# A change to a kernel

A Trainium2 kernel in raw Bass. Each change is traced through the code before it is run; then its result is given, and at the end why.

## The inputs

From the reference program:

~~~python
D_MODEL = 1024
BATCH = 1
SEQ = 512
DEPTH = 2
RG_WIDTH = 1024
RG_BLOCKS = 16
RG_BLOCK_DIM = RG_WIDTH // RG_BLOCKS
CONV_WIDTH = 4
RG_C = 8.0
SB_HEADS = 8
SB_HEAD_DIM = 64
SB_WIDTH = SB_HEADS * SB_HEAD_DIM
FOX_HEADS = 8
FOX_HEAD_DIM = 64
FOX_WIDTH = FOX_HEADS * FOX_HEAD_DIM
N_BRANCHES = 3
D_FF = 2816
Q_BLOCK = 128
N_SUBLAYERS = 3
EPS = 1e-6
IN_SIZES = (RG_WIDTH, RG_WIDTH, 3 * SB_WIDTH, 3 * FOX_WIDTH, FOX_HEADS, N_BRANCHES * D_MODEL)
N_IN = sum(IN_SIZES)
kernel_name = "hybrid_rglru_stickbreak_fox_macaron_adaln"
_drawn_inputs = setup_inputs
def setup_inputs(seed: int = 0) -> dict:
    key = jax.random.key(seed)
    ks = jax.random.split(key, 32)
    f32 = jnp.float32
    L, D = DEPTH, D_MODEL
    def nrm(k, shape, fan_in, mult=1.0):
        return jax.random.normal(k, shape, f32) * (mult * fan_in ** -0.5)
    def gain(k, shape):
        return 1.0 + 0.01 * jax.random.normal(k, shape, f32)
    def small(k, shape):
        return 0.01 * jax.random.normal(k, shape, f32)
    a_c = jax.random.uniform(ks[12], (L, RG_WIDTH), f32, 0.9, 0.999)
    a = a_c ** (1.0 / RG_C)
    rg_lam = jnp.log(a) - jnp.log1p(-a)
    return {
        "x": jax.random.normal(ks[0], (BATCH, SEQ, D), f32),
        "c": jax.random.normal(ks[1], (BATCH, D), f32),
        "ffn1_norm": gain(ks[2], (L, D)),
        "ffn1_w1": nrm(ks[3], (L, D, D_FF), D),
        "ffn1_w3": nrm(ks[4], (L, D, D_FF), D),
        "ffn1_w2": nrm(ks[5], (L, D_FF, D), D_FF),
        "mix_norm": gain(ks[6], (L, D)),
        "w_in": nrm(ks[7], (L, D, N_IN), D),
        "conv_w": nrm(ks[8], (L, CONV_WIDTH, RG_WIDTH), CONV_WIDTH),
        "conv_b": small(ks[9], (L, RG_WIDTH)),
        "rg_wa": nrm(ks[10], (L, RG_BLOCKS, RG_BLOCK_DIM, RG_BLOCK_DIM), RG_BLOCK_DIM),
        "rg_ba": small(ks[11], (L, RG_WIDTH)),
        "rg_wx": nrm(ks[13], (L, RG_BLOCKS, RG_BLOCK_DIM, RG_BLOCK_DIM), RG_BLOCK_DIM),
        "rg_bx": small(ks[14], (L, RG_WIDTH)),
        "rg_lam": rg_lam,
        "fox_bf": jax.random.uniform(ks[15], (L, FOX_HEADS), f32, 2.0, 5.0),
        "merge_b": small(ks[16], (L, N_BRANCHES * D)),
        "w_rg": nrm(ks[17], (L, RG_WIDTH, D), RG_WIDTH),
        "w_sb": nrm(ks[18], (L, SB_WIDTH, D), SB_WIDTH),
        "w_fox": nrm(ks[19], (L, FOX_WIDTH, D), FOX_WIDTH),
        "w_o": nrm(ks[20], (L, D, D), D),
        "ffn2_norm": gain(ks[21], (L, D)),
        "ffn2_w1": nrm(ks[22], (L, D, D_FF), D),
        "ffn2_w3": nrm(ks[23], (L, D, D_FF), D),
        "ffn2_w2": nrm(ks[24], (L, D_FF, D), D_FF),
        "ada_w": nrm(ks[25], (L, D, N_SUBLAYERS * 3 * D), D, 0.1),
        "ada_b": small(ks[26], (L, N_SUBLAYERS * 3 * D)),
        "final_norm": gain(ks[27], (D,)),
        "final_ada_w": nrm(ks[28], (D, 2 * D), D, 0.1),
        "final_ada_b": small(ks[29], (2 * D,)),
    }
def setup_inputs(seed=0):
    import zlib
    import numpy as np
    out = dict(_drawn_inputs(seed))
    spreads = {}
    factors = {'ffn1_norm': 8.0,
     'mix_norm': 7.141,
     'rg_ba': 40.046,
     'rg_bx': 32.16,
     'merge_b': 25.251,
     'ffn2_norm': 27.759,
     'final_norm': 39.027,
     'final_ada_b': 4.052,
     'conv_b': 5.665}
    for name, (base, spread) in spreads.items():
        noise = np.random.default_rng([zlib.crc32(name.encode()), seed]).standard_normal(out[name].shape)
        drawn = base * np.exp(spread * noise) if base else spread * noise
        out[name] = __import__('jax').numpy.asarray(drawn.astype(out[name].dtype))
    for name, factor in factors.items():
        out[name] = (out[name] * factor).astype(out[name].dtype)
    return out
~~~

## The kernel

This version passes the check below. Parts that the changes do not touch are left out, as marked.

~~~python
from contextlib import ExitStack
import concourse.bass as bass
from concourse import mybir
F32 = mybir.dt.float32
F32R = mybir.dt.float32r
ALU = mybir.AluOpType
ACT = mybir.ActivationFunctionType
AX = mybir.AxisListType
P = 128
D = 1024
T = 512
DEPTH = 2
DFF = 2816
KD = D // P
KF = DFF // P
UB = 8
HEADS = 8
PAIRS = HEADS
HD = 64
TT = T // P
EPS = 1e-6
HALF = (slice(0, T // 2), slice(T // 2, T))
NEG = -(2.0 ** 100)
FFN_UNITS = 2 * KF + KF * KD // UB
U_FFN = (0, FFN_UNITS + 88)
U_RG = FFN_UNITS
U_QKV = U_RG + 2 * KD
U_MERGE = U_QKV + 3 * PAIRS
U_WO = U_MERGE + 5 * KD
UNITS = 2 * FFN_UNITS + 88
AHEAD = 3
RAW, RING = 2, 4
assert UNITS % RING == 0 and U_WO + KD == U_FFN[1]
V_NORM1, V_NORM2, V_NORM3 = 0, 8, 16
V_ADAB = 24
V_CONVW = 96
V_CONVB, V_BA, V_BX, V_LAM = 128, 136, 144, 152
V_MERGEB = 160
V_FOXB = 184
NV = 185
SB_AT = [(0, 0), (1, 0), (2, 0), (1, 384)]
FX_AT = [(1, 384), (2, 0), (1, 0), (0, 0)]
CHUNK = [(0, 512), (512, 512), (1024, 256)]
NS = 1280
INSIDE = [n for n in range(KD) if (n + 1) * KF % UB]
TILE_ENDS = len(INSIDE)
QUAD = 32
G0 = 2
class Signal:
    def __init__(self, sem, per_layer, before=0):
        self.sem, self.per_layer, self.before = sem, per_layer, before
    def at(self, l, k):
        assert k + self.before > 0
        return l * self.per_layer + k + self.before
def trunk(nc, w_units, ada_w, vecs, wf, wab, c_rows, x_in, out):
    with ExitStack() as ctx:
        def sb(name, shape, dt=F32):
            return ctx.enter_context(nc.sbuf_tensor(name, shape, dt))
        def sig(name, per_layer=0, before=0):
            return Signal(ctx.enter_context(nc.semaphore(name)), per_layer, before)
        x = sb("x", [P, KD, T])
        h_hi = sb("h_hi", [P, KD, T], F32R)
        h_lo = sb("h_lo", [P, KD, T], F32R)
# ... lines 64 to 78 left out
        one_col = sb("one_col", [P, 1])
# ... lines 80 to 91 left out
        ARENA = 110720
        sb("arena", [P, ARENA // 4])
        def at(name, offset, shape, dt=F32):
            size = 4
            for s in shape[1:]:
                size *= s
            assert offset + size <= ARENA, (name, offset + size)
            return nc.alloc_sbuf_tensor_at(name, shape, dt, offset=base + offset)
# ... lines 100 to 128 left out
        e_f = [at(f"e_f{i}", 81920 + 10240 * i, [P, NS]) for i in range(2)]
        e_lo = [at(f"e_lo{i}", 81920 + 10240 * i, [P, NS], F32R) for i in range(2)]
        e_hi = [at(f"e_hi{i}", 87040 + 10240 * i, [P, NS], F32R) for i in range(2)]
# ... lines 132 to 140 left out
        bank = [ctx.enter_context(nc.psum_tensor(f"bank{i}", [P, T], F32)) for i in range(8)]
        BS = 6
# ... lines 143 to 212 left out
        kl = sig("kl", PAIRS)
        vt_ready = sig("vt_ready", PAIRS)
        vt_done = sig("vt_done", PAIRS)
        vh = sig("vh", PAIRS)
        vl = sig("vl", PAIRS)
        v_zero = sig("v_zero", 2)
        z_done = sig("z_done", 3 * 2 * PAIRS)
        abs_ready = sig("abs_ready", 3 * HEADS)
        exp_ready = sig("exp_ready", HEADS)
        lnp_ready = sig("lnp_ready", HEADS)
        sp_ready = sig("sp_ready", 3 * HEADS)
        sph = sig("sph", HEADS)
        spl = sig("spl", HEADS)
        suf_done = sig("suf_done", 3 * 2 * PAIRS)
        w_ready = sig("w_ready", 3 * HEADS)
        eh = sig("eh", HEADS)
        el = sig("el", HEADS)
        max_ready = sig("max_ready", TT * HEADS)
        p_ready = sig("p_ready", TT * HEADS)
        rs_ready = sig("rs_ready", HEADS)
        pn_ready = sig("pn_ready", TT * HEADS)
        ph = sig("ph", 3 * HEADS)
# ... lines 235 to 245 left out
            def load_unit(l, u, idx=None):
                sp.wait_ge(unit_lo.sem, unit_lo.at(l, u - RAW + 1))
                idx = l * UNITS + u if idx is None else idx
                sp.dma_start(raw[u % RAW][:, :, :], w_units[idx]).then_inc(raw_loaded[u % RAW].sem, 16)
            def load_ada(l, a):
                sp.wait_ge(ada_done.sem, ada_done.at(l, a - 1))
                sp.dma_start(ada[a % 2][:, :], ada_w[l * 72 + a + 16]).then_inc(ada_loaded[a % 2].sem, 16)
# ... lines 253 to 290 left out
        def _(gp):
            def const(i, fn):
                if i:
                    gp.wait_ge(consts.sem, i)
                fn().then_inc(consts.sem, 1)
# ... lines 296 to 306 left out
            def lo(l, u):
                gp.wait_ge(unit_hi.sem, unit_hi.at(l, u + 1))
                s = u % RING
                nc.gpsimd.tensor_tensor(w_lo[s][:, :, :], raw[u % RAW][:, :, :], w_hi[s][:, :, :].bitcast(F32),
                                        ALU.subtract).then_inc(unit_lo.sem, 1)
            def wab_lo_part(l, c):
                gp.wait_ge(wabh.sem, wabh.at(l, c + 1))
                nc.gpsimd.tensor_tensor(wab_lo[c % 2][:, :, :], wab_raw[:, c, :, :],
                                        wab_hi[c % 2][:, :, :].bitcast(F32), ALU.subtract).then_inc(wabl.sem, 1)
            with gp.Fori(0, DEPTH) as l:
                for u in range(UNITS):
# ... lines 318 to 323 left out
        def _(act):
            A = nc.scalar.activation
            def tick(l, u):
                n = u + AHEAD
                slot = n % RAW
                act.wait_ge(raw_loaded[slot].sem, raw_loaded[slot].at(l, 16 * (n // RAW + 1)))
                if n >= RING:
                    act.wait_ge(unit_done.sem, unit_done.at(l, n - RING + 1))
                A(w_hi[n % RING][:, :, :], raw[slot][:, :, :], ACT.Copy).then_inc(unit_hi.sem, 1)
            def square(l, m, n, cols=slice(0, T)):
                if n >= 3:
                    act.wait_ge(sqsum_ready.sem, sqsum_ready.at(l, 8 * m + n - 2))
                A((tmp[n % 2] if n else sqsum)[:, cols], x[:, n, cols], ACT.Square).then_inc(sq_ready.sem, 1)
            def norm(l, m, h):
                act.wait_ge(sumsq.sem, sumsq.at(l, 2 * m + h + 1))
                A(rstd[:, HALF[h]], bank[BS][:, HALF[h]], ACT.Ln, bias=eps_col[:, 0:1], scale=1.0 / D)\
                    .then_inc(ln_ready.sem, 1)
                act.wait_ge(ln_ready.sem, ln_ready.at(l, 2 * m + h + 1))
                A(rstd[:, HALF[h]], rstd[:, HALF[h]], ACT.Exp, scale=-0.5).then_inc(rstd_ready.sem, 1)
# ... lines 343 to 389 left out
            def g_round(l, s, f):
                act.wait_ge(g_ready.sem, g_ready.at(l, s * KF + f + 1))
                A(g_hi[:, f, :], tmp[2 + f % 2][:, :], ACT.Copy).then_inc(gh_ready.sem, 1)
            def rg_1(l, c):
                u = U_RG + 2 * c
                if c % 2:
                    tick(l, u)
                act.wait_ge(unit_done.sem, unit_done.at(l, u + 1))
                if c >= 2:
                    act.wait_ge(ix_ready.sem, ix_ready.at(l, c - 1))
                A(xa[c % 2][:, :], bank[2 * (c % 2)][:, :], ACT.Identity, bias=vec[:, V_CONVB + c:V_CONVB + c + 1],
                  scale=vec[:, V_CONVW + 24 + c:V_CONVW + 25 + c]).then_inc(xa0_ready.sem, 1)
                if c == 0:
                    act.wait_ge(wab_loaded.sem, wab_loaded.at(l, 16))
                if c >= 2:
                    act.wait_ge(gates_done.sem, gates_done.at(l, c - 1))
                A(wab_hi[c % 2][:, :, :], wab_raw[:, c, :, :], ACT.Copy).then_inc(wabh.sem, 1)
                tick(l, u + 1)
                act.wait_ge(unit_done.sem, unit_done.at(l, u + 2))
                if c >= 4:
                    act.wait_ge(yal.sem, yal.at(l, c - 3))
                A(gel[c % 4][:, :], bank[2 * (c % 2) + 1][:, :], ACT.Gelu_apprx_tanh).then_inc(gelu_ready.sem, 1)
            def rg_2(l, c0, nxt):
                both = (c0, c0 + 1)
                tick(l, U_RG + 2 * c0 + 4)
                nc.scalar.preload_act_table_set("sigmoid_and_others")
                for c in both:
                    s, b = c % 2, 4 + 2 * (c % 2)
                    act.wait_ge(gates_done.sem, gates_done.at(l, c + 1))
                    if c >= 2:
                        act.wait_ge(scan_ready.sem, scan_ready.at(l, c - 1))
                    A(gr[s][:, :], bank[b][:, :], ACT.Sigmoid, bias=vec[:, V_BA + c:V_BA + c + 1])\
                        .then_inc(r_ready.sem, 1)
                    A(gi[s][:, :], bank[b + 1][:, :], ACT.Sigmoid, bias=vec[:, V_BX + c:V_BX + c + 1])\
                        .then_inc(i_ready.sem, 1)
                for c in both:
                    if c == 0:
                        act.wait_ge(sp_set.sem, sp_set.at(l, 2))
                    act.wait_ge(r_ready.sem, r_ready.at(l, c + 1))
                    if c >= 2:
                        act.wait_ge(ya_ready.sem, ya_ready.at(l, c - 1))
                    A(gt[c % 2][:, :], gr[c % 2][:, :], ACT.Tanh, scale=pos_sp[:, c:c + 1]).then_inc(t_ready.sem, 1)
                nc.scalar.preload_act_table_set("natural_log_exp_and_others")
                for c in both:
                    act.wait_ge(t_ready.sem, t_ready.at(l, c + 1))
                    A(gr[c % 2][:, :], gr[c % 2][:, :], ACT.Exp, scale=neg_sp[:, c:c + 1]).then_inc(a_ready.sem, 1)
                if c0 == 0:
                    act.wait_ge(fx_step.sem, fx_step.at(l, 1))
                    A(fx_b[:, :], fx_a[:, :], ACT.Abs).then_inc(fx_act.sem, 1)
                    act.wait_ge(fx_act.sem, fx_act.at(l, 1))
                    A(fx_b[:, :], fx_b[:, :], ACT.Exp, scale=-1.0).then_inc(fx_act.sem, 1)
                    act.wait_ge(fx_act.sem, fx_act.at(l, 2))
                    A(fx_b[:, :], fx_b[:, :], ACT.Ln, bias=one_col[0:HEADS, 0:1]).then_inc(fx_act.sem, 1)
                nc.scalar.preload_act_table_set("sqrt_and_others")
                for c in both:
                    act.wait_ge(s_ready.sem, s_ready.at(l, c + 1))
                    A(gt[c % 2][:, :], gt[c % 2][:, :], ACT.Sqrt).then_inc(sqrt_ready.sem, 1)
                nc.scalar.preload_act_table_set(nxt)
            def q_round(l, p):
                u = U_QKV + 3 * p
                if p:
                    tick(l, u)
                act.wait_ge(unit_done.sem, unit_done.at(l, u + 1))
                if p:
                    act.wait_ge(z_done.sem, z_done.at(l, 6 * p))
                A(q_hi[:, :], bank[QKV_BANK(p, 0)][:, :], ACT.Copy, scale=HD ** -0.5).then_inc(qh.sem, 1)
            def k_round(l, p):
                u = U_QKV + 3 * p + 1
                tick(l, u)
                act.wait_ge(unit_done.sem, unit_done.at(l, u + 1))
                A(k_hi[:, :], bank[QKV_BANK(p, 1)][:, :], ACT.Copy).then_inc(kh.sem, 1)
            def v_copy(l, p):
                u = U_QKV + 3 * p + 2
                tick(l, u)
                act.wait_ge(unit_done.sem, unit_done.at(l, u + 1))
                if p:
                    act.wait_ge(vt_done.sem, vt_done.at(l, p))
                A(vt[:, :], bank[QKV_BANK(p, 2)][:, :], ACT.Copy).then_inc(vt_ready.sem, 1)
            def v_round(l, p):
                act.wait_ge(vt_done.sem, vt_done.at(l, p + 1))
                if p:
                    act.wait_ge(pv_head.sem, pv_head.at(l, 2 * p))
                if p == 0:
                    act.wait_ge(v_zero.sem, v_zero.at(l, 1))
                src = bank[7][:, :].rearrange("p (j e d) -> p j e d", j=TT, e=2)
                for e in range(2):
                    i = A(v_hi[:, :, e * (P + HD):e * (P + HD) + HD], src[:, :, e, :], ACT.Copy)
                i.then_inc(vh.sem, 1)
            def sb_1(l, p, e):
                n = 2 * p + e
                if n >= 2:
                    act.wait_ge(pv_head.sem, pv_head.at(l, n - 1))
                for c, (o, w) in enumerate(CHUNK):
                    act.wait_ge(z_done.sem, z_done.at(l, 3 * n + c + 1))
                    A(e_f[e][:, o:o + w], bank[ZB[e][c]][:, 0:w], ACT.Abs).then_inc(abs_ready.sem, 1)
                act.wait_ge(abs_ready.sem, abs_ready.at(l, 3 * n + 3))
                A(e_f[e][:, :], e_f[e][:, :], ACT.Exp, scale=-1.0).then_inc(exp_ready.sem, 1)
                act.wait_ge(exp_ready.sem, exp_ready.at(l, n + 1))
                A(e_f[e][:, :], e_f[e][:, :], ACT.Ln, bias=one_col[:, 0:1]).then_inc(lnp_ready.sem, 1)
            def sb_2(l, p, e):
                n = 2 * p + e
                for c, (o, w) in enumerate(CHUNK):
                    act.wait_ge(suf_done.sem, suf_done.at(l, 3 * n + 3))
                    A(e_f[e][:, o:o + w], bank[ZB[e][c]][:, 0:w], ACT.Exp).then_inc(w_ready.sem, 1)
            def fx_1(l, p, e):
                n = 2 * (p - 4) + e
                act.wait_ge(max_ready.sem, max_ready.at(l, TT * n + TT))
                for i in range(TT):
                    b, o = FX_AT[i]
                    A(e_f[e][:, 512 * b + o:512 * b + o + P * (i + 1)], bank[ZB[e][b]][:, o:o + P * (i + 1)], ACT.Exp,
                      bias=negmax[:, e, i:i + 1], accum_out=psums[:, e, i:i + 1]).then_inc(p_ready.sem, 1)
            def fx_2(l, p, e):
                n = 2 * (p - 4) + e
                act.wait_ge(suf_done.sem, suf_done.at(l, 6 * p + 3 * e + 3))
                for c, (o, w) in enumerate(CHUNK):
                    A(e_hi[e][:, o:o + w], bank[ZB[e][c]][:, 0:w], ACT.Copy).then_inc(ph.sem, 1)
            def y_round(l, p):
                act.wait_ge(pv_head.sem, pv_head.at(l, 2 * p + 2))
                if p == 0:
                    act.wait_ge(yal.sem, yal.at(l, KD))
                A(yb_hi[:, p, :], bank[7][:, :], ACT.Copy).then_inc(ybh.sem, 1)
            def merge(l, n):
                u = U_MERGE + 5 * n
                for g in range(3):
# ... lines 514 to 517 left out
                    A(sg[g][:, :], bank[g][:, :], ACT.Sigmoid,
                      bias=vec[:, V_MERGEB + 8 * g + n:V_MERGEB + 8 * g + n + 1]).then_inc(sg_ready.sem, 1)
                tick(l, u + 3)
                tick(l, u + 4)
# ... lines 522 to 603 left out
            for h in range(2):
                if h:
                    norm(DEPTH, -1, 1)
                for k in range(KD):
                    act.wait_ge(xr_ready.sem, xr_ready.at(DEPTH, 8 * h + k + 1))
                    t = fin[k // 2][:, k % 2, HALF[h]]
                    A(t, t, ACT.Identity, bias=mod[:, k:k + 1], scale=nscale[:, 0, k:k + 1]).then_inc(fin_ready.sem, 1)
        @block.vector
        def _(dve):
            V = nc.vector
            def ada_tile(l, a):
                col = (a + 16) % 72
                dve.wait_ge(ada_loaded[a % 2].sem, ada_loaded[a % 2].at(l, 16 * (a // 2 + 1)))
                V.tensor_tensor_reduce(ada[a % 2][:, :], ada[a % 2][:, :], c_act[:, :], 1.0, 0.0, ALU.mult, ALU.add,
                                       mod[:, col:col + 1]).then_inc(ada_done.sem, 1)
            def mod_bias(l, a1, c0, c1):
                dve.wait_ge(ada_done.sem, ada_done.at(l, a1))
                V.tensor_tensor(mod[:, c0:c1], mod[:, c0:c1], vec[:, V_ADAB + c0:V_ADAB + c1],
                                ALU.add).then_inc(mod_set.sem, 1)
            def scale_col(l, k, vnorm, group):
                dve.wait_ge(mod_set.sem, mod_set.at(l, k))
                V.scalar_tensor_tensor(out=nscale[:, group, :], in0=mod[:, 24 * group + 8:24 * group + 16], scalar=1.0,
                                       in1=vec[:, vnorm:vnorm + 8], op0=ALU.add,
                                       op1=ALU.mult).then_inc(nscale_set.sem, 1)
            def gate_col(l, s, group, half):
                V.tensor_scalar(gatec[:, :], mod[:, 24 * group + 16:24 * group + 24], 1.0, half, ALU.add,
                                ALU.mult).then_inc(gate_set.sem, 1)
                dve.wait_ge(gate_set.sem, gate_set.at(l, s + 1))
            def square_add(l, m, n, cols=slice(0, T), h=0):
                if n == 0:
                    return
                dve.wait_ge(sq_ready.sem, sq_ready.at(l, 9 * m + n + h + 1))
                if n > 1:
                    dve.wait_ge(sqsum_ready.sem, sqsum_ready.at(l, 8 * m + n + h - 1))
                V.tensor_tensor(sqsum[:, cols], sqsum[:, cols], tmp[n % 2][:, cols],
                                ALU.add).then_inc(sqsum_ready.sem, 1)
            def h_tiles(l, m, h):
                dve.wait_ge(rstd_ready.sem, rstd_ready.at(l, 2 * m + h + 1))
                j0 = 16 * (m + 1) + 8 * h
                def rest(k):
                    dve.wait_ge(hf_ready.sem, hf_ready.at(l, j0 + k + 1))
                    V.tensor_tensor(h_lo[:, k, HALF[h]], tmp[2 + k % 2][:, HALF[h]],
                                    h_hi[:, k, HALF[h]].bitcast(F32), ALU.subtract).then_inc(hl_ready.sem, 1)
                for k in range(KD):
                    if k >= 2:
# ... lines 649 to 653 left out
                rest(KD - 1)
            def x_add(bnk, n, cols=slice(0, T)):
                V.scalar_tensor_tensor(out=x[:, n, cols], in0=bnk[:, cols], scalar=gatec[:, n:n + 1], in1=x[:, n, cols],
                                       op0=ALU.mult, op1=ALU.add).then_inc(x_ready.sem, 1)
            def ffn(l, s):
                u0 = U_FFN[s]
                tiles = (lambda u: [u] if u < 56 else []) if s == 0 else (
                    lambda u: [56 + u - 6] if 6 <= u < 22 else [])
                def gl(f):
                    dve.wait_ge(gh_ready.sem, gh_ready.at(l, s * KF + f + 1))
                    V.tensor_tensor(g_lo[:, f, :], tmp[2 + f % 2][:, :], g_hi[:, f, :].bitcast(F32),
                                    ALU.subtract).then_inc(gl_ready.sem, 1)
                for f in range(KF):
                    for u in (2 * f, 2 * f + 1):
# ... lines 668 to 709 left out
            def rg_1(l, c):
                s = c % 2
                dve.wait_ge(xa0_ready.sem, xa0_ready.at(l, c + 1))
                for j in range(3):
                    if j:
                        dve.wait_ge(conv.sem, conv.at(l, 3 * c + j))
                    V.scalar_tensor_tensor(out=xa[s][:, 3 - j:T], in0=bank[2 * s][:, 0:T - 3 + j],
                                           scalar=vec[:, V_CONVW + 8 * j + c:V_CONVW + 8 * j + c + 1],
                                           in1=xa[s][:, 3 - j:T], op0=ALU.mult, op1=ALU.add).then_inc(conv.sem, 1)
                dve.wait_ge(conv.sem, conv.at(l, 3 * c + 3))
                if c >= 2:
                    dve.wait_ge(gates_done.sem, gates_done.at(l, c - 1))
                V.tensor_copy(xa_hi[s][:, :], xa[s][:, :]).then_inc(xah.sem, 1)
                dve.wait_ge(xah.sem, xah.at(l, c + 1))
                V.tensor_tensor(xa_lo[s][:, :], xa[s][:, :], xa_hi[s][:, :].bitcast(F32),
                                ALU.subtract).then_inc(xal.sem, 1)
            def rg_2(l, c0):
                both = (c0, c0 + 1)
                for c in both:
                    dve.wait_ge(i_ready.sem, i_ready.at(l, c + 1))
                    V.tensor_tensor(gi[c % 2][:, :], gi[c % 2][:, :], xa[c % 2][:, :], ALU.mult)\
                        .then_inc(ix_ready.sem, 1)
                for c in both:
                    s = c % 2
                    dve.wait_ge(a_ready.sem, a_ready.at(l, c + 1))
                    V.tensor_tensor(asq[s][:, :], gr[s][:, :], gr[s][:, :], ALU.mult).then_inc(asq_ready.sem, 1)
                    dve.wait_ge(asq_ready.sem, asq_ready.at(l, c + 1))
                    V.scalar_tensor_tensor(out=gt[s][:, :], in0=asq[s][:, :], scalar=1.0, in1=gt[s][:, :], op0=ALU.add,
                                           op1=ALU.mult).then_inc(s_ready.sem, 1)
                for c in both:
                    s, g = c % 2, c % 4
                    dve.wait_ge(ix_ready.sem, ix_ready.at(l, c + 1))
                    dve.wait_ge(sqrt_ready.sem, sqrt_ready.at(l, c + 1))
                    V.tensor_tensor(gi[s][:, :], gt[s][:, :], gi[s][:, :], ALU.mult).then_inc(u_ready.sem, 1)
                    dve.wait_ge(u_ready.sem, u_ready.at(l, c + 1))
                    V.tensor_tensor_scan(gt[s][:, :], gr[s][:, :], gi[s][:, :], 0.0, ALU.mult, ALU.add)\
                        .then_inc(scan_ready.sem, 1)
                    dve.wait_ge(scan_ready.sem, scan_ready.at(l, c + 1))
                    dve.wait_ge(gelu_ready.sem, gelu_ready.at(l, c + 1))
                    V.tensor_tensor(gel[g][:, :], gel[g][:, :], gt[s][:, :], ALU.mult).then_inc(ya_ready.sem, 1)
                    dve.wait_ge(ya_ready.sem, ya_ready.at(l, c + 1))
                    V.tensor_copy(ya_hi[:, c, :], gel[g][:, :]).then_inc(yah.sem, 1)
                    dve.wait_ge(yah.sem, yah.at(l, c + 1))
                    V.tensor_tensor(ya_lo[:, c, :], gel[g][:, :], ya_hi[:, c, :].bitcast(F32),
                                    ALU.subtract).then_inc(yal.sem, 1)
            def softplus_lambda(l):
                n = [0]
                def step(i):
                    i.then_inc(sp_step.sem, 1)
                    n[0] += 1
                    dve.wait_ge(sp_step.sem, sp_step.at(l, n[0]))
# ... lines 761 to 776 left out
                V.scalar_tensor_tensor(out=spc[:, 0, :], in0=spc[:, 4, :], scalar=2.0, in1=spc[:, 5, :],
                                       op0=ALU.mult, op1=ALU.add).then_inc(sp_exp.sem, 1)
                dve.wait_ge(sp_exp.sem, sp_exp.at(l, 2))
                V.tensor_scalar(neg_sp[:, :], spc[:, 0, :], -8.0, None, ALU.mult).then_inc(sp_set.sem, 1)
                V.tensor_scalar(pos_sp[:, :], spc[:, 0, :], 8.0, None, ALU.mult).then_inc(sp_set.sem, 1)
            def forget_1(l):
                dve.wait_ge(foxf_done.sem, foxf_done.at(l, 1))
                b = vec[0:HEADS, V_FOXB:V_FOXB + 1]
                V.tensor_scalar(fx_a[:, :], bank[7][0:HEADS, :], b, None, ALU.add).then_inc(fx_step.sem, 1)
            def forget_2(l):
                dve.wait_ge(fx_act.sem, fx_act.at(l, 1))
                V.memset(decay[:, :].bitcast(F32), 0.0).then_inc(nch.sem, 1)
                V.tensor_scalar(fx_a[:, :], fx_a[:, :], -1.0, 0.0, ALU.mult, ALU.max).then_inc(fx_step.sem, 1)
                dve.wait_ge(fx_step.sem, fx_step.at(l, 2))
                dve.wait_ge(fx_act.sem, fx_act.at(l, 3))
                V.tensor_tensor_scan(fx_c[:, :], fx_a[:, :], fx_b[:, :], 0.0, ALU.add, ALU.add)\
                    .then_inc(fx_step.sem, 1)
                dve.wait_ge(fx_step.sem, fx_step.at(l, 3))
                dve.wait_ge(nch.sem, nch.at(l, 1))
                V.tensor_copy(decay[0:HEADS, :], fx_c[:, :]).then_inc(nch.sem, 1)
                dve.wait_ge(nch.sem, nch.at(l, 2))
                V.tensor_tensor(decay[QUAD:QUAD + HEADS, :], fx_c[:, :], decay[0:HEADS, :].bitcast(F32),
                                ALU.subtract).then_inc(ncl.sem, 1)
            def q_rest(l, p):
                dve.wait_ge(qh.sem, qh.at(l, p + 1))
                V.scalar_tensor_tensor(out=q_lo[:, :], in0=bank[QKV_BANK(p, 0)][:, :], scalar=HD ** -0.5,
                                       in1=q_hi[:, :].bitcast(F32), op0=ALU.mult,
                                       op1=ALU.subtract).then_inc(ql.sem, 1)
            def k_rest(l, p):
                dve.wait_ge(kh.sem, kh.at(l, p + 1))
                V.tensor_tensor(k_lo[:, :], bank[QKV_BANK(p, 1)][:, :], k_hi[:, :].bitcast(F32),
                                ALU.subtract).then_inc(kl.sem, 1)
            def v_rest(l, p):
                if p == 0:
                    dve.wait_ge(v_zero.sem, v_zero.at(l, 2))
                dve.wait_ge(vh.sem, vh.at(l, p + 1))
                src = bank[7][:, :].rearrange("p (j e d) -> p j e d", j=TT, e=2)
                for e in range(2):
                    o = e * (P + HD)
                    i = V.tensor_tensor(v_lo[:, :, o:o + HD], src[:, :, e, :], v_hi[:, :, o:o + HD].bitcast(F32),
                                        ALU.subtract)
                i.then_inc(vl.sem, 1)
            def sb_softplus(l, p, e):
                n = 2 * p + e
                dve.wait_ge(lnp_ready.sem, lnp_ready.at(l, n + 1))
                for c, (o, w) in enumerate(CHUNK):
                    V.scalar_tensor_tensor(out=e_f[e][:, o:o + w], in0=bank[ZB[e][c]][:, 0:w], scalar=0.0,
                                           in1=e_f[e][:, o:o + w], op0=ALU.max,
                                           op1=ALU.add).then_inc(sp_ready.sem, 1)
                dve.wait_ge(sp_ready.sem, sp_ready.at(l, 3 * n + 3))
                V.tensor_copy(e_hi[e][:, :], e_f[e][:, :]).then_inc(sph.sem, 1)
                dve.wait_ge(sph.sem, sph.at(l, n + 1))
                V.tensor_tensor(e_lo[e][:, :], e_f[e][:, :], e_hi[e][:, :].bitcast(F32),
                                ALU.subtract).then_inc(spl.sem, 1)
            def sb_split(l, p, e):
                n = 2 * p + e
                dve.wait_ge(w_ready.sem, w_ready.at(l, 3 * n + 3))
                V.tensor_copy(e_hi[e][:, :], e_f[e][:, :]).then_inc(eh.sem, 1)
                dve.wait_ge(eh.sem, eh.at(l, n + 1))
                V.tensor_tensor(e_lo[e][:, :], e_f[e][:, :], e_hi[e][:, :].bitcast(F32),
                                ALU.subtract).then_inc(el.sem, 1)
            def fx_max(l, p, e):
                n = 2 * (p - 4) + e
                dve.wait_ge(pv_head.sem, pv_head.at(l, 2 * p + e - 1))
                dve.wait_ge(z_done.sem, z_done.at(l, 6 * p + 3 * e + 3))
                for i in range(TT):
                    b, o = FX_AT[i]
                    V.tensor_reduce(negmax[:, e, i:i + 1], bank[ZB[e][b]][:, o:o + P * (i + 1)], AX.X, ALU.max,
                                    negate=True).then_inc(max_ready.sem, 1)
            def fx_norm(l, p, e):
                n = 2 * (p - 4) + e
                dve.wait_ge(p_ready.sem, p_ready.at(l, TT * n + TT))
                V.reciprocal(rsums[:, e, :], psums[:, e, :]).then_inc(rs_ready.sem, 1)
                dve.wait_ge(rs_ready.sem, rs_ready.at(l, n + 1))
                for i in range(TT):
                    b, o = FX_AT[i]
                    t = e_f[e][:, 512 * b + o:512 * b + o + P * (i + 1)]
                    V.tensor_scalar(t, t, rsums[:, e, i:i + 1], None, ALU.mult).then_inc(pn_ready.sem, 1)
            def fx_split(l, p, e):
                n = 2 * (p - 4) + e
                for c, (o, w) in enumerate(CHUNK):
                    dve.wait_ge(ph.sem, ph.at(l, 3 * n + c + 1))
                    V.tensor_tensor(e_lo[e][:, o:o + w], bank[ZB[e][c]][:, 0:w], e_hi[e][:, o:o + w].bitcast(F32),
                                    ALU.subtract).then_inc(pl.sem, 1)
            def y_rest(l, p):
                dve.wait_ge(ybh.sem, ybh.at(l, p + 1))
                V.tensor_tensor(yb_lo[:, p, :], bank[7][:, :], yb_hi[:, p, :].bitcast(F32),
                                ALU.subtract).then_inc(ybl.sem, 1)
            def merge(l, n):
                u = U_MERGE + 5 * n
                m0 = 5 * n
# ... lines 868 to 875 left out
                dve.wait_ge(mx_step.sem, mx_step.at(l, m0 + 2))
                V.tensor_tensor(mx[:, :], mx[:, :], sg[1][:, :], ALU.add).then_inc(mx_step.sem, 1)
                dve.wait_ge(mx_step.sem, mx_step.at(l, m0 + 4))
                V.tensor_tensor(mx[:, :], mx[:, :], sg[2][:, :], ALU.add).then_inc(mx_step.sem, 1)
                dve.wait_ge(mxh.sem, mxh.at(l, n + 1))
                V.tensor_tensor(mx_lo[:, n, :], mx[:, :], mx_hi[:, n, :].bitcast(F32),
                                ALU.subtract).then_inc(mxl.sem, 1)
            V.memset(eps_col[:, :], EPS).then_inc(consts_v.sem, 1)
            V.memset(one_col[:, :], 1.0).then_inc(consts_v.sem, 1)
            dve.wait_ge(silu_c.sem, 1)
            dve.wait_ge(vec_loaded.sem, 16)
            def ada_tile_0(a):
                g, i = divmod(a, G0)
                dve.wait_ge(ada0_loaded[g].sem, 16)
                V.tensor_tensor_reduce(ada0[g][:, i, :], ada0[g][:, i, :], c_act[:, :], 1.0, 0.0, ALU.mult, ALU.add,
                                       mod[:, a:a + 1]).then_inc(ada_done.sem, 1)
# ... lines 892 to 901 left out
            with dve.Fori(0, DEPTH) as l:
# ... lines 903 to 907 left out
                dve.wait_ge(wfh.sem, wfh.at(l, 1))
                V.tensor_tensor(wf_lo[:, :, :], wf_raw[:, :, :], wf_hi[:, :, :].bitcast(F32),
                                ALU.subtract).then_inc(wfl.sem, 1)
                softplus_lambda(l)
                for c in range(0, KD, 2):
                    rg_1(l, c)
                    rg_1(l, c + 1)
                    if c == 0:
                        forget_1(l)
                    rg_2(l, c)
                    if c == 0:
                        forget_2(l)
                q_rest(l, 0)
                k_rest(l, 0)
                V.memset(v_hi[:, :, :].bitcast(F32), 0.0).then_inc(v_zero.sem, 1)
                V.memset(v_lo[:, :, :].bitcast(F32), 0.0).then_inc(v_zero.sem, 1)
                for p in range(PAIRS):
                    if p < 4:
                        v_rest(l, p)
                        sb_softplus(l, p, 0)
                        sb_softplus(l, p, 1)
# ... lines 929 to 963 left out
        def _(pe):
            def mm3(o, wh, wl, xh, xl, start, stop):
                nc.tensor.matmul(o, wh, xh, start=start, stop=False, skip_group_check=True)
                nc.tensor.matmul(o, wh, xl, start=False, stop=False, skip_group_check=True)
                return nc.tensor.matmul(o, wl, xh, start=False, stop=stop, skip_group_check=True)
            def unit(l, u, bnk, hi, lo):
                s = u % RING
                pe.wait_ge(unit_lo.sem, unit_lo.at(l, u + 1))
                for k in range(KD):
                    i = mm3(bnk, w_hi[s][:, k, :], w_lo[s][:, k, :], hi[:, k, :], lo[:, k, :], k == 0, k == KD - 1)
                i.then_inc(unit_done.sem, 1)
            def pair(l, u, b0, b1, hi, lo, ready=None):
                pe.wait_ge(unit_lo.sem, unit_lo.at(l, u + 2))
                for k in range(KD):
                    if ready:
                        pe.wait_ge(ready.sem, ready.at(l, k + 1))
                    for j, b in ((0, b0), (1, b1)):
                        s = (u + j) % RING
                        i = mm3(bank[b][:, :], w_hi[s][:, k, :], w_lo[s][:, k, :], hi[:, k, :], lo[:, k, :], k == 0,
                                k == KD - 1)
                        if k == KD - 1:
                            i.then_inc(unit_done.sem, 1)
# ... lines 986 to 1009 left out
            def sum_squares(l, m, h):
                pe.wait_ge(sqsum_ready.sem, sqsum_ready.at(l, 8 * m + 7 + h))
                if h:
                    pe.wait_ge(ln_ready.sem, ln_ready.at(l, 2 * m + 1))
                nc.tensor.matmul(bank[BS][:, HALF[h]], ones_r[:, :].bitcast(F32), sqsum[:, HALF[h]], start=h == 0,
                                 stop=True, skip_group_check=True).then_inc(sumsq.sem, 1)
# ... lines 1016 to 1052 left out
            def gates(l, c):
                pe.wait_ge(xal.sem, xal.at(l, c + 1))
                pe.wait_ge(wabl.sem, wabl.at(l, c + 1))
                if c == 1:
                    pe.wait_ge(fx_step.sem, fx_step.at(l, 1))
                if c >= 2:
                    pe.wait_ge(i_ready.sem, i_ready.at(l, c - 1))
                for j in range(2):
                    i = mm3(bank[4 + 2 * (c % 2) + j][:, :], wab_hi[c % 2][:, j, :], wab_lo[c % 2][:, j, :],
                            xa_hi[c % 2][:, :], xa_lo[c % 2][:, :], True, True)
                i.then_inc(gates_done.sem, 1)
            def scores(l, p, e):
# ... lines 1065 to 1073 left out
                    pe.wait_ge(ql.sem, ql.at(l, p + 1))
                    pe.wait_ge(kl.sem, kl.at(l, p + 1))
                if p == 4 and e == 0:
                    pe.wait_ge(ncl.sem, ncl.at(l, 1))
                if p >= 1:
                    if p <= 4:
                        pe.wait_ge(w_ready.sem, w_ready.at(l, 3 * (n - 2) + 3))
                    else:
                        pe.wait_ge(pl.sem, pl.at(l, 3 * (n - 8 - 2) + 3))
                order = [0, 1, 3, 2] if p < 4 else [3, 2, 0, 1]
                for i in order:
                    b, o = (SB_AT if p < 4 else FX_AT)[i]
                    begins = o == 0
                    if p < 4:
                        w = T - P * i
                        dst = bank[ZB[e][b]][:, o:o + w]
                        mm3(dst, k_hi[r, P * i:P * i + P], k_lo[r, P * i:P * i + P], q_hi[r, P * i:T],
                            q_lo[r, P * i:T], begins, False)
                        last = nc.tensor.matmul(dst[:, 0:P], ident_r[:, :], mask_sb[:, :], start=False, stop=False,
# ... lines 1093 to 1097 left out
                        mm3(dst, q_hi[r, P * i:P * i + P], q_lo[r, P * i:P * i + P], k_hi[r, 0:w], k_lo[r, 0:w],
                            begins, False)
                        nc.tensor.matmul(dst, pick[:, h:h + 1].to_broadcast([P, P]), decay[:, 0:w], start=False,
                                         stop=False, skip_group_check=True)
                        last = nc.tensor.matmul(dst[:, P * i:w], ident_r[:, :], mask_fx[:, :], start=False,
                                                stop=False, skip_group_check=True)
                    if (b == 0) or (b == 2) or o == 384:
                        last.then_inc(z_done.sem, 1)
            def suffix(l, p, e):
                pe.wait_ge(spl.sem, spl.at(l, 2 * p + e + 1))
                for i in (0, 1, 3, 2):
                    b, o = SB_AT[i]
                    for j in range(i, TT):
                        bj, oj = SB_AT[j]
                        w = T - P * j
                        dst = bank[ZB[e][b]][:, o + P * (j - i):o + P * (j - i) + w]
                        for src in (e_hi[e], e_lo[e]):
                            last = nc.tensor.matmul(dst, (ntri_r if i == j else nones_r)[:, :],
                                                    src[:, 512 * bj + oj:512 * bj + oj + w], start=False,
                                                    stop=False, skip_group_check=True)
                    if i != 1:
                        last.then_inc(suf_done.sem, 1)
            def turn(l, p, e):
                pe.wait_ge(pn_ready.sem, pn_ready.at(l, TT * (2 * (p - 4) + e) + TT))
                for j in (0, 1, 3, 2):
                    b, o = SB_AT[j]
                    for i in range(j, TT):
                        bi, oi = FX_AT[i]
                        src = 512 * bi + oi + P * j
                        last = nc.tensor.transpose(bank[ZB[e][b]][:, o + P * (i - j):o + P * (i - j) + P],
                                                   e_f[e][:, src:src + P], ident[:, :])
                    if j != 1:
                        last.then_inc(suf_done.sem, 1)
            def values(l, p, e):
                if e == 0:
# ... lines 1133 to 1144 left out
            def turn_v(l, p):
                pe.wait_ge(vt_ready.sem, vt_ready.at(l, p + 1))
                if p:
                    pe.wait_ge(ybl.sem, ybl.at(l, p))
                for j in range(TT):
                    i = nc.tensor.transpose(bank[7][:, P * j:P * j + P], vt[:, P * j:P * j + P], ident[:, :])
                i.then_inc(vt_done.sem, 1)
            def qkv(l, p, j):
                if p == 0:
                    if j == 1:
                        pe.wait_ge(gelu_ready.sem, gelu_ready.at(l, KD - 1))
                    else:
                        pe.wait_ge(conv.sem, conv.at(l, 3 * (KD - 1 + j // 2)))
                else:
                    pe.wait_ge((vt_ready, ql, kl)[j].sem, (vt_ready, ql, kl)[j].at(l, p + (0 if j == 0 else 1)))
                unit(l, U_QKV + 3 * p + j, bank[QKV_BANK(p, j)][:, :], h_hi, h_lo)
            pe.wait_ge(consts_v.sem, 10)
            sum_squares(0, -1, 0)
            with pe.Fori(0, DEPTH) as l:
# ... lines 1164 to 1182 left out
                qkv(l, 0, 2)
                for p in range(PAIRS):
                    nxt = p + 1 < PAIRS
                    middle = suffix if p < 4 else turn
                    scores(l, p, 0)
                    scores(l, p, 1)
                    turn_v(l, p)
                    if nxt:
                        qkv(l, p + 1, 0)
                    middle(l, p, 0)
                    middle(l, p, 1)
                    if nxt:
                        qkv(l, p + 1, 1)
                    values(l, p, 0)
                    values(l, p, 1)
                    if nxt:
                        qkv(l, p + 1, 2)
                pe.wait_ge(pl.sem, pl.at(l, 3 * HEADS))
                for n in range(KD):
                    u = U_MERGE + 5 * n
                    for g in range(3):
                        if n:
                            pe.wait_ge(sg_ready.sem, sg_ready.at(l, 3 * n - 2 + g))
                        unit(l, u + g, bank[g][:, :], h_hi, h_lo)
                    if n == 0:
                        pe.wait_ge(yal.sem, yal.at(l, KD))
                    if n:
                        pe.wait_ge(mx_step.sem, mx_step.at(l, 5 * n))
                    unit(l, u + 3, bank[3][:, :], ya_hi, ya_lo)
                    if n == 0:
                        pe.wait_ge(ybl.sem, ybl.at(l, PAIRS))
                    s = (u + 4) % RING
                    pe.wait_ge(unit_lo.sem, unit_lo.at(l, u + 5))
# ... lines 1216 to 1237 left out
ZB = [(4, 5, 6), (1, 2, 3)]
def QKV_BANK(p, j):
    return j if p == 0 else 0
def WO_BANK(n):
    return n % 4
# ... lines 1243 to 1245 left out
    def cols(w):
        k, n = w.shape
        return w.reshape(k // P, P, n // P, P).transpose(2, 1, 0, 3)
# ... lines 1249 to 1251 left out
        def ffn(u, w1, w3, w2):
            units[u:u + 2 * KF:2] = cols(w1)
            units[u + 1:u + 2 * KF:2] = cols(w3)
            d = cols(w2).transpose(0, 2, 1, 3).reshape(-1, UB, P, P)
            units[u + 2 * KF:u + FFN_UNITS] = d.transpose(0, 2, 1, 3)
# ... lines 1257 to 1274 left out
    def rows(w):
        return w.T.reshape(-1, P, w.shape[0])
    ada_w = np.concatenate([rows(g["ada_w"][l]) for l in range(DEPTH)] + [rows(g["final_ada_w"])])
    vecs = np.zeros((DEPTH + 1, P, NV), np.float32)
    def put(l, c, v):
        v = v.reshape(-1, P).T
        vecs[l, :, c:c + v.shape[1]] = v
# ... lines 1282 to 1301 left out
def kernel(**inputs):
    import numpy as np
    import concourse.bacc as bacc
    from concourse.bass_utils import run_bass_kernel_spmd
    nc = bacc.Bacc("TRN2", target_bir_lowering=False, num_devices=1)
    arrays = {k: np.ascontiguousarray(v) for k, v in _layout(inputs).items()}
    args = {k: nc.dram_tensor(k, v.shape, mybir.dt.from_np(v.dtype), kind="ExternalInput").ap()
            for k, v in arrays.items()}
    y = nc.dram_tensor("y", (KD, P, T), F32, kind="ExternalOutput").ap()
    trunk(nc, out=y, **args)
    r = run_bass_kernel_spmd(nc, [arrays], core_ids=[0])
    return np.ascontiguousarray(r.results[0]["y"].reshape(D, T).T).reshape(1, T, D)
~~~

## The check

Each version is built for the chip and then run in the instruction-level simulator with its race detector on. The run must end, and the outputs must be finite and agree with the reference within bounds. A version can fail by a data race, a semaphore race, a deadlock, NaN or inf, wrong values, a read of memory that it has not written, or a refusal by the build. The simulator fills memory that was never written with NaN and refuses most reads of bytes that still belong to an earlier tile.

## Change 1, to the kernel above

~~~diff
--- before.py
+++ after.py
@@ -42,6 +42,8 @@
 FX_AT = [(1, 384), (2, 0), (1, 0), (0, 0)]
 CHUNK = [(0, 512), (512, 512), (1024, 256)]
 NS = 1280
+SB_ORDER = (1, 2, 0)
+PART = [slice(512, NS), slice(0, 512)]
 INSIDE = [n for n in range(KD) if (n + 1) * KF % UB]
 TILE_ENDS = len(INSIDE)
 QUAD = 32
@@ -51,7 +53,7 @@
         self.sem, self.per_layer, self.before = sem, per_layer, before
     def at(self, l, k):
         assert k + self.before > 0
-        return l * self.per_layer + k + self.before
+        return l * self.per_layer + (k + self.before)
 def trunk(nc, w_units, ada_w, vecs, wf, wab, c_rows, x_in, out):
     with ExitStack() as ctx:
         def sb(name, shape, dt=F32):
@@ -219,10 +221,8 @@
         z_done = sig("z_done", 3 * 2 * PAIRS)
         abs_ready = sig("abs_ready", 3 * HEADS)
         exp_ready = sig("exp_ready", HEADS)
-        lnp_ready = sig("lnp_ready", HEADS)
-        sp_ready = sig("sp_ready", 3 * HEADS)
-        sph = sig("sph", HEADS)
-        spl = sig("spl", HEADS)
+        lnp_ready = sig("lnp_ready", 2 * HEADS)
+        softplus = sig("softplus", 7 * HEADS)
         suf_done = sig("suf_done", 3 * 2 * PAIRS)
         w_ready = sig("w_ready", 3 * HEADS)
         eh = sig("eh", HEADS)
@@ -479,17 +479,19 @@
                 n = 2 * p + e
                 if n >= 2:
                     act.wait_ge(pv_head.sem, pv_head.at(l, n - 1))
-                for c, (o, w) in enumerate(CHUNK):
-                    act.wait_ge(z_done.sem, z_done.at(l, 3 * n + c + 1))
+                for i, c in enumerate(SB_ORDER):
+                    o, w = CHUNK[c]
+                    act.wait_ge(z_done.sem, z_done.at(l, 3 * n + i + 1))
                     A(e_f[e][:, o:o + w], bank[ZB[e][c]][:, 0:w], ACT.Abs).then_inc(abs_ready.sem, 1)
                 act.wait_ge(abs_ready.sem, abs_ready.at(l, 3 * n + 3))
                 A(e_f[e][:, :], e_f[e][:, :], ACT.Exp, scale=-1.0).then_inc(exp_ready.sem, 1)
                 act.wait_ge(exp_ready.sem, exp_ready.at(l, n + 1))
-                A(e_f[e][:, :], e_f[e][:, :], ACT.Ln, bias=one_col[:, 0:1]).then_inc(lnp_ready.sem, 1)
+                for part in PART:
+                    A(e_f[e][:, part], e_f[e][:, part], ACT.Ln, bias=one_col[:, 0:1]).then_inc(lnp_ready.sem, 1)
             def sb_2(l, p, e):
                 n = 2 * p + e
+                act.wait_ge(suf_done.sem, suf_done.at(l, 3 * n + 3))
                 for c, (o, w) in enumerate(CHUNK):
-                    act.wait_ge(suf_done.sem, suf_done.at(l, 3 * n + 3))
                     A(e_f[e][:, o:o + w], bank[ZB[e][c]][:, 0:w], ACT.Exp).then_inc(w_ready.sem, 1)
             def fx_1(l, p, e):
                 n = 2 * (p - 4) + e
@@ -818,16 +820,19 @@
                 i.then_inc(vl.sem, 1)
             def sb_softplus(l, p, e):
                 n = 2 * p + e
-                dve.wait_ge(lnp_ready.sem, lnp_ready.at(l, n + 1))
-                for c, (o, w) in enumerate(CHUNK):
-                    V.scalar_tensor_tensor(out=e_f[e][:, o:o + w], in0=bank[ZB[e][c]][:, 0:w], scalar=0.0,
-                                           in1=e_f[e][:, o:o + w], op0=ALU.max,
-                                           op1=ALU.add).then_inc(sp_ready.sem, 1)
-                dve.wait_ge(sp_ready.sem, sp_ready.at(l, 3 * n + 3))
-                V.tensor_copy(e_hi[e][:, :], e_f[e][:, :]).then_inc(sph.sem, 1)
-                dve.wait_ge(sph.sem, sph.at(l, n + 1))
-                V.tensor_tensor(e_lo[e][:, :], e_f[e][:, :], e_hi[e][:, :].bitcast(F32),
-                                ALU.subtract).then_inc(spl.sem, 1)
+                for h, part in enumerate(PART):
+                    dve.wait_ge(lnp_ready.sem, lnp_ready.at(l, 2 * n + h + 1))
+                    for c in ((1, 2), (0,))[h]:
+                        o, w = CHUNK[c]
+                        V.scalar_tensor_tensor(out=e_f[e][:, o:o + w], in0=bank[ZB[e][c]][:, 0:w], scalar=0.0,
+                                               in1=e_f[e][:, o:o + w], op0=ALU.max,
+                                               op1=ALU.add).then_inc(softplus.sem, 1)
+                    done = 7 * n + (2, 5)[h]
+                    dve.wait_ge(softplus.sem, softplus.at(l, done))
+                    V.tensor_copy(e_hi[e][:, part], e_f[e][:, part]).then_inc(softplus.sem, 1)
+                    dve.wait_ge(softplus.sem, softplus.at(l, done + 1))
+                    V.tensor_tensor(e_lo[e][:, part], e_f[e][:, part], e_hi[e][:, part].bitcast(F32),
+                                    ALU.subtract).then_inc(softplus.sem, 1)
             def sb_split(l, p, e):
                 n = 2 * p + e
                 dve.wait_ge(w_ready.sem, w_ready.at(l, 3 * n + 3))
@@ -854,8 +859,8 @@
                     V.tensor_scalar(t, t, rsums[:, e, i:i + 1], None, ALU.mult).then_inc(pn_ready.sem, 1)
             def fx_split(l, p, e):
                 n = 2 * (p - 4) + e
+                dve.wait_ge(ph.sem, ph.at(l, 3 * n + 3))
                 for c, (o, w) in enumerate(CHUNK):
-                    dve.wait_ge(ph.sem, ph.at(l, 3 * n + c + 1))
                     V.tensor_tensor(e_lo[e][:, o:o + w], bank[ZB[e][c]][:, 0:w], e_hi[e][:, o:o + w].bitcast(F32),
                                     ALU.subtract).then_inc(pl.sem, 1)
             def y_rest(l, p):
@@ -914,9 +919,9 @@
                     rg_1(l, c + 1)
                     if c == 0:
                         forget_1(l)
+                    if c == 2:
+                        forget_2(l)
                     rg_2(l, c)
-                    if c == 0:
-                        forget_2(l)
                 q_rest(l, 0)
                 k_rest(l, 0)
                 V.memset(v_hi[:, :, :].bitcast(F32), 0.0).then_inc(v_zero.sem, 1)
@@ -1080,7 +1085,7 @@
                         pe.wait_ge(w_ready.sem, w_ready.at(l, 3 * (n - 2) + 3))
                     else:
                         pe.wait_ge(pl.sem, pl.at(l, 3 * (n - 8 - 2) + 3))
-                order = [0, 1, 3, 2] if p < 4 else [3, 2, 0, 1]
+                order = [1, 3, 2, 0] if p < 4 else [3, 2, 0, 1]
                 for i in order:
                     b, o = (SB_AT if p < 4 else FX_AT)[i]
                     begins = o == 0
@@ -1104,9 +1109,12 @@
                     if (b == 0) or (b == 2) or o == 384:
                         last.then_inc(z_done.sem, 1)
             def suffix(l, p, e):
-                pe.wait_ge(spl.sem, spl.at(l, 2 * p + e + 1))
-                for i in (0, 1, 3, 2):
+                for i in (3, 2, 1, 0):
                     b, o = SB_AT[i]
+                    if i == 3:
+                        pe.wait_ge(softplus.sem, softplus.at(l, 7 * (2 * p + e) + 4))
+                    if i == 0:
+                        pe.wait_ge(softplus.sem, softplus.at(l, 7 * (2 * p + e) + 7))
                     for j in range(i, TT):
                         bj, oj = SB_AT[j]
                         w = T - P * j
@@ -1115,7 +1123,7 @@
                             last = nc.tensor.matmul(dst, (ntri_r if i == j else nones_r)[:, :],
                                                     src[:, 512 * bj + oj:512 * bj + oj + w], start=False,
                                                     stop=False, skip_group_check=True)
-                    if i != 1:
+                    if i != 3:
                         last.then_inc(suf_done.sem, 1)
             def turn(l, p, e):
                 pe.wait_ge(pn_ready.sem, pn_ready.at(l, TT * (2 * (p - 4) + e) + TT))
@@ -1189,6 +1197,8 @@
                     turn_v(l, p)
                     if nxt:
                         qkv(l, p + 1, 0)
+                    else:
+                        unit(l, U_MERGE, bank[0][:, :], h_hi, h_lo)
                     middle(l, p, 0)
                     middle(l, p, 1)
                     if nxt:
@@ -1203,7 +1213,8 @@
                     for g in range(3):
                         if n:
                             pe.wait_ge(sg_ready.sem, sg_ready.at(l, 3 * n - 2 + g))
-                        unit(l, u + g, bank[g][:, :], h_hi, h_lo)
+                        if n or g:
+                            unit(l, u + g, bank[g][:, :], h_hi, h_lo)
                     if n == 0:
                         pe.wait_ge(yal.sem, yal.at(l, KD))
                     if n:
~~~

### Trace

1. Hunks in diff order.
   - `SB_ORDER`, `PART`: new constants; `PART` covers columns 512..1279, then 0..511.
   - `Signal.at`: brackets around `k + self.before`.
   - Semaphores: `lnp_ready` gets 16 per layer; `softplus` (56 per layer) replaces `sp_ready`, `sph`, `spl`.
   - ACT `sb_1`: Abs in chunk order 1, 2, 0; Ln in two parts. `sb_2`: wait hoisted out of its loop.
   - DVE `sb_softplus`: two parts, one semaphore. `fx_split`: one wait at 3n+3.
   - DVE main loop: `forget_2` moves from after `rg_2(l, 0)` to before `rg_2(l, 2)`.
   - PE `scores`: order [1, 3, 2, 0] for p < 4. `suffix`: order 3, 2, 1, 0 with two waits and moved increments.
   - PE: unit `U_MERGE` into bank 0 is issued at p = 7 before `turn`; the merge loop skips n = 0, g = 0.

2. `return l * self.per_layer + (k + self.before)`. The integer is the same for every l and k. Only the grouping of the expression on the loop value differs.

3. Does the Abs order match the order in which banks finish? `SB_AT` is (0,0), (1,0), (2,0), (1,384). Under [1, 3, 2, 0], the first tile, i=1, starts chunk bank 1 with `begins` true and fills columns 0..383. Then i=3 writes columns 384..511 with start false; the bits there were cleared by i=1's start over the whole bank, so it overwrites first. It has o == 384 and increments `z_done`. Then i=2 (bank 2) increments, then i=0 (bank 0). The three counts mean chunks 1, 2, 0, and `SB_ORDER = (1, 2, 0)` waits 3n+1, 3n+2, 3n+3 for exactly those. For n=7 the last is 24, and `fx_max` at p=4, e=0 continues from 24+3. The counts agree.

4. Can the new `scores` order write a bank before its earlier reader is done? At p=0, e=1, `ZB[1] = (1, 2, 3)`, so the first write now goes to bank 2, which holds V for pair 0, and not to bank 1. The waits for p=0 lie in omitted lines 1065 to 1073. The printed remainder shows those lines, and the `w_ready` waits, standing before `for i in order:`, while the printed start of the loop body has no wait of its own. Whatever they wait for is therefore met before the first matmul in any order. For p >= 1 the wait `w_ready.at(l, 3 * (n - 2) + 3)` covers all three chunk reads of `sb_2`.

5. Ln split. `lnp_ready` receives two increments per head: n=0 gives 1, 2; n=3 gives 7, 8; n=7 gives 15, 16. DVE waits 2n+h+1, and 16 per layer matches. Part 0 is done at 2n+1 while ACT may still run the second Ln on columns 0..511. DVE then touches only columns 512..1279 of `e_f`, `e_hi`, `e_lo`. The bytes are disjoint.

6. `softplus` counts. For n=0: chunks 1 and 2 give 1, 2; the wait is `7 * n + 2`; the copy gives 3; the wait is 3; the subtract gives 4. Part 1: chunk 0 gives 5, the wait is 5, the copy 6, the wait 6, the subtract 7. For n=7 these run 50..56, and `7 * HEADS` is 56.
   Could a different increment satisfy PE's wait for 4? All increments come from VectorE. The candidate stealer is chunk 0's increment, following the subtract. The PSUM page of the Trainium skill calls the VectorE queue strict FIFO, and the vector page says a next instruction starts only after the pipe empties, apart from unheld starts. Here, between the subtract and the next operation, stands a wait on `lnp_ready`. Completion in order is what the increments rely on. The danger is small.

7. Does aliasing spoil the split? `e_lo[e]` starts at the same offset as `e_f[e]` (81920 + 10240e), 5120 bytes, and `e_hi[e]` follows at 87040. The subtract `e_lo[part] = e_f[part] - e_hi[part]` is in place, element for element, and only within its part. Chunk 0's later operation reads `e_f` columns 0..511, untouched by part 0. The older readers of `e_hi` are ordered by `pv_head` before Abs, then Exp, Ln and `lnp_ready`.

8. `suffix`, order 3, 2, 1, 0. With i=3, source columns 896..1023; with i=2, j=2 reads 1024..1279 and j=3 reads 896..1023; with i=1, j=1 reads 512..895, then 1024..1279 and 896..1023. All lie at 512 or above, so the wait for 7n+4 suffices. With i=0, j=0 reads 0..511, behind the wait for 7n+7.
   Can PE collide with DVE in PSUM? While i=3, 2, 1 write chunk banks 1 and 2 of `ZB[e]`, DVE may still read chunk bank 0 for its last max-add. For e=0 those are banks 5 and 6 against 4. The reads of banks 5 and 6 ended at 7n+2. Bank 4 is written only after 7n+7. No bank is shared.
   Increments come at i=2, 1, 0: three per head, and `sb_2` waits for the third, 3n+3, which follows everything since matmuls complete in program order. All writes use start=False onto set bits, so the sums do not depend on order beyond rounding.

9. `sb_2` and `fx_split`. `sb_2` repeated one wait three times; one is enough. `fx_split` now waits for all three Copies. ACT's Copies depend on `suf_done`, not on `pl` within the head, so no cycle appears.

10. `forget_2` later: can anything need it in between? DVE runs `rg_2(l,0)`, `rg_1(l,2)`, `rg_1(l,3)`, then `forget_2`. It waits for `fx_act` 1 and 3, which ACT gives in its `rg_2(l, 0)` ahead of the Sqrt. Those ACT steps need only `fx_step` 1 from `forget_1`. The consumer `ncl` is awaited at p == 4, far later. `gates(l, 1)` needs only `fx_step` 1.
    Could `fx_a`, `fx_b` be overwritten meanwhile? Placement is partly in omitted lines. DVE's extra work writes `xa`, `xa_hi`, `xa_lo` slots 0 and 1, which were already in use for c=0, 1 around `forget_1`. ACT's own c=2 writes had no wait on `forget_2` before either, so their exposure is unchanged in kind. The subtract has both SBUF inputs starting at partition 0, hence in one quadrant.

11. Early `U_MERGE`. Is bank 0 free at p=7? For p > 0 `QKV_BANK` is 0. `qkv(7,1)` waited `ql` 8 and `qkv(7,2)` waited `kl` 8, so Q and K were read. V's reader is `v_copy(7)`, and `turn_v(7)` waits `vt_ready` 8 just before the new unit. `ZB` uses banks 1..6 and turned V and y use bank 7; the part of `values` left out cannot be inspected.
    Are the weights there? ACT's `tick(l, u)` in `q_round(7)`, u = U_QKV+21, rounds n = U_QKV+24 = U_MERGE, waiting only for unit_done U_QKV+21, given by `qkv(6,2)`. That tick precedes `v_copy(7)` on ACT, so PE's wait on `unit_lo` U_MERGE+1 closes without needing later PE work.

12. Order of `unit_done`: `qkv(7,2)` ends at U_MERGE, the new unit makes U_MERGE+1, then g=1, 2 continue. No count is skipped or doubled, since `if n or g` drops the old one. `qkv` for the next pair does not exist at p=7, so bank 0 is next written at n=1 behind `sg_ready` 1, after ACT has read it. The skipped `pl` wait guarded banks in `ZB`, not bank 0. `h_hi` and `h_lo` are still needed by g=1, 2, so they are live.

13. Removed names: the printed code has no remaining use of `sp_ready`, `sph` or `spl`; omitted lines are not judged. Operand kinds are the same as before, only sliced narrower.

14. Weighing: no printed line yields a failure. The riskiest new access is PE's suffix writes and reads begun at 7n+4 while DVE finishes chunk 0; disjoint columns and banks, with the 7n+7 wait before i=0, close it. Second is the early write of bank 0, closed by `vt_ready` 8. The forecast is that the version should pass, with residual doubt on omitted lines.

Verdict before the run: it passes the check (chance of passing: 89 in 100).

### Result

The version passed the check.

## Why change 1 passed

A near version read memory that it had not written, or went out of bounds:

~~~text
RuntimeError: Attempt to read data for sbuf tensor e_lo0_106 (id: 101) accessed memory that's potentially conflicting with
  - e_f0_104 (line 101, 
~~~

From that version to this one:

~~~diff
--- before.py
+++ after.py
@@ -491,7 +491,6 @@
             def sb_2(l, p, e):
                 n = 2 * p + e
-                for i, c in enumerate((2, 1, 0)):
-                    o, w = CHUNK[c]
-                    act.wait_ge(suf_done.sem, suf_done.at(l, 3 * n + i + 1))
+                act.wait_ge(suf_done.sem, suf_done.at(l, 3 * n + 3))
+                for c, (o, w) in enumerate(CHUNK):
                     A(e_f[e][:, o:o + w], bank[ZB[e][c]][:, 0:w], ACT.Exp).then_inc(w_ready.sem, 1)
             def fx_1(l, p, e):
~~~

The fragile place is `sb_2`'s write of `e_f[e]`. `e_lo[e]` and `e_f[e]` are both placed at `81920 + 10240 * i`, and 1280 columns of four bytes fill the same 5120 bytes. So the Exp results land on the low halves that `suffix` still multiplies. In the new order i=3, 2, 1, 0 the first `suf_done` follows i=2, yet i=1 still reads columns 512..1279 and i=0 reads all of 0..1279. Only the third increment, after i=0, means that `suffix` has no read of `e_lo[e]` left. The line `act.wait_ge(suf_done.sem, suf_done.at(l, 3 * n + 3))` waits for it. The PSUM page adds that MATMULs complete in program order.

The near version waited `3 * n + i + 1` over chunks 2, 1, 0. Chunk 2, columns 1024..1279, was rewritten at 3n+1 with i=1 and i=0 to come; chunk 1, columns 512..1023, at 3n+2 with i=0 to come. Its PSUM banks were finished, but the SBUF sources were not free. The message names a read of `e_lo0` against `e_f0` and no instruction; in the printed code the reads of `e_lo` that the early waits leave open are the matmuls of `suffix`. The deciding rule comes from the code's offsets and the message.

On a chip. No chip run of this version is shown, and a pass in the simulator leaves that open.

The trace in hindsight. The forecast was right. Step 8 decided it: `sb_2` "waits for the third, 3n+3, which follows everything". Step 11 is inexact where it has the tick "waiting only for unit_done U_QKV+21": `tick` also waits for `raw_loaded[slot]`, whose load waits in turn for an earlier `unit_lo`, so its conclusion still holds. Yet the alias was weighed in step 7 only for the VectorE subtract, and step 9 called one wait "enough" without tying the `e_f` write to the `e_lo` reads. Step 8 listed only j=0's columns for i=0, which reads all of 0..1279. Step 14 set the reads of `suffix` against VectorE's work on chunk 0, while the near version broke on ScalarE's write in `sb_2`. Steps 4, 10, 11 and 13 rest partly on left-out lines, and step 6's "The danger is small" is a guess about completion order. The pass settles those doubts for the simulator only.

To carry over. When a kernel replaces one final wait by per-chunk waits, check that the counted step frees the bytes about to be written, aliased tensors included, and not only that it finishes the bank about to be read. In a triangular sum, list every source column the remaining steps still read.
